# A change to a kernel

A Trainium2 kernel in raw Bass. Each change is traced through the code before it is run; then its result is given, and at the end why.

## The inputs

From the reference program:

~~~python
D_MODEL = 1024
BATCH = 1
SEQ = 256
DEPTH = 2
CHUNK = 64
D_POOL = D_MODEL // 4
POOL_WINDOWS = (2, 4, 8, 16)
N_POOL_GROUPS = len(POOL_WINDOWS)
POOL_GROUP = D_POOL // N_POOL_GROUPS
D_GMLP = 3 * D_MODEL // 8
GMLP_HEADS = 4
GMLP_HEAD_DIM = D_GMLP // GMLP_HEADS
GMLP_BLOCK = 128
D_CONV = D_MODEL - D_POOL - D_GMLP
CONV_WIDTH = 31
D_MIX = D_POOL + D_GMLP + D_CONV
D_IN = D_POOL + 2 * D_GMLP + 2 * D_CONV
D_FF = 2816
N_EXPERTS = 8
TOP_K = 2
D_FF_EXPERT = 3584
N_DENSE = (DEPTH + 1) // 2
N_MOE = DEPTH // 2
EPS = 1e-6
HEAD_DIM = 64
SWA_Q_HEADS = 8
SWA_KV_HEADS = 2
SWA_G = SWA_Q_HEADS // SWA_KV_HEADS
DSA_Q_HEADS = 8
DSA_KV_HEADS = 1
DSA_G = DSA_Q_HEADS // DSA_KV_HEADS
IDX_HEADS = 8
IDX_DIM = 32
TOPK_MAX = 256
WINDOW = 128
BLOCK = 128
ROPE_THETA = 10000.0
PLE_DIM = 256
MIX_WIDTH = (SWA_Q_HEADS + DSA_Q_HEADS) * HEAD_DIM
D_FF_2 = -(-(8 * D_MODEL) // (3 * 256)) * 256
DN_ALPHA = (2 * DEPTH) ** 0.25
DN_BETA = (8 * DEPTH) ** -0.25
LN_EPS = 1e-5
def setup_inputs(seed=0):
    out = dict(first_inputs(seed))
    for name, value in second_inputs(seed + 1).items():
        if name != "x":
            out[name + "_2"] = value
    return out
def setup_inputs(seed=0):
    import zlib
    import numpy as np
    out = dict(_drawn_inputs(seed))
    spreads = {}
    factors = {'attn_sinks_2': 8.0, 'idx_k_g_2': 8.0, 'idx_k_b_2': 8.0}
    for name, (base, spread) in spreads.items():
        noise = np.random.default_rng([zlib.crc32(name.encode()), seed]).standard_normal(out[name].shape)
        drawn = base * np.exp(spread * noise) if base else spread * noise
        out[name] = __import__('jax').numpy.asarray(drawn.astype(out[name].dtype))
    for name, factor in factors.items():
        out[name] = (out[name] * factor).astype(out[name].dtype)
    return out
~~~

## The kernel

This version passes the check below. Parts that the changes do not touch are left out, as marked.

~~~python
from contextlib import ExitStack
import numpy as np
import concourse.bass as bass
from concourse import mybir
P128 = 128
SEQ, D = 256, 1024
NB = SEQ // P128
KT = D // P128
DEPTH = 2
D_POOL, D_GM, D_CONV = 256, 384, 384
WINDOWS = (2, 4, 8, 16)
GROUP = D_POOL // len(WINDOWS)
GM_HEADS = 4
GM_HD = D_GM // GM_HEADS
CHUNK = 64
TAPS = 31
D_IN = D_POOL + 2 * D_GM + 2 * D_CONV
U0, V0 = D_POOL, D_POOL + D_GM
CV0, CG0 = V0 + D_GM, V0 + D_GM + D_CONV
D_FF, D_FF_E, EXPERTS = 2816, 3584, 8
EPS, LN_EPS = 1e-6, 1e-5
HD, Q_HEADS = 64, 8
IDX_HEADS, IDX_DIM = 8, 32
PLE = 256
TOPK = 64
ALPHA = (2 * DEPTH) ** 0.25
# ... lines 27 to 38 left out
R_N1, R_N2, R_DWB, R_LNG, R_LNB, R_PWB, R_PSC, R_DW = 0, 2, 4, 6, 8, 10, 12, 14
R_GMB = R_DW + DEPTH * TAPS
ROWS = R_GMB + DEPTH * GM_HEADS
def shape_constants():
    f32 = np.float32
    s = np.arange(SEQ)
    band = np.zeros((SEQ, len(WINDOWS), SEQ), f32)
    for g, w in enumerate(WINDOWS):
        inside = (s[:, None] <= s[None, :]) & (s[None, :] - s[:, None] < w)
        band[:, g] = inside / np.minimum(s + 1, w)[None, :].astype(f32) - np.eye(SEQ)
# ... lines 49 to 51 left out
    masks = np.stack([np.concatenate([older, causal], 1),
                      np.concatenate([np.zeros_like(causal), causal], 1)], 1).astype(f32)
    freq = np.concatenate([
        f32(10000.0) ** (-np.arange(h, dtype=f32) / f32(h)) for h in (HD // 2, IDX_DIM // 2)]).astype(f32)
    e = np.arange(EXPERTS)
    lower = (e[None, :] < e[:, None]).astype(f32).reshape(1, -1)
    moe = np.stack([i[:, None] < i[None, :], np.ones((P128, P128)), np.broadcast_to(i[None, :], (P128, P128))], 1).astype(f32)
    return {"c_ident": np.eye(P128, dtype=f32), "c_band": band, "c_masks": masks,
            "c_freq": freq.reshape(1, -1), "c_lower": lower, "c_moe": moe}
def build_program(nc, T):
# ... lines 62 to 66 left out
    with ctx:
        def sb(name, shape, dt=f32):
            return ctx.enter_context(nc.sbuf_tensor(name, shape, dt))
        def sem(name):
            return ctx.enter_context(nc.semaphore(name))
        def sb_rounded(name, shape):
            start = -(-nc.sbuf_base // 32) * 32
            wide = sb(name, shape)
            return wide, nc.alloc_sbuf_tensor_at(name + "_rounded", shape, f32r, offset=start)
        ident = sb("ident", [128, 128])
        band = sb("band", [128, NB, 4, SEQ])
        masks = sb("masks", [128, 2, 256])
        freq = sb("freq", [128, 48])
        lower = sb("lower", [128, EXPERTS, EXPERTS])
        parc = sb("parc", [128, KT, ROWS])
        router = sb("router", [128, KT, EXPERTS])
        poolw = sb("poolw", [128, DEPTH, 2, 128])
        wst = sb("wst", [128, DEPTH, GM_HEADS, 128])
        gmg = sb("gmg", [128, DEPTH, D_GM])
        sink = sb("sink", [128, DEPTH, Q_HEADS])
        ikg = sb("ikg", [128, DEPTH, IDX_DIM])
        ikb = sb("ikb", [128, DEPTH, IDX_DIM])
        pin = sb("pin", [128, NB, PLE])
        lnp = sb("lnp", [128, DEPTH, 4, D])
        lni = sb("lni", [128, 3, D])
        X = sb("X", [128, NB, D])
# ... lines 93 to 106 left out
        posi = sb("posi", [128, NB], mybir.dt.int32)
        SCR, SCRr = sb_rounded("SCR", [128, 16600])
        ps = ctx.enter_context(nc.psum_tensor("ps", [128, 8, 512], f32))
# ... lines 110 to 134 left out
        at = [0]
        def scr(n):
            at[0] += n
            assert at[0] <= 16600
            return SCR[:, at[0] - n:at[0]]
        def scr_r(n):
            at[0] += n
            return SCRr[:, at[0] - n:at[0]]
        Pm = scr(2 * D_IN).rearrange("p (b n) -> p b n", b=2)
        GH = scr(2 * D_CONV).rearrange("p (b n) -> p b n", b=2)
        CT = scr(3 * (SEQ + TAPS - 1)).rearrange("p (t n) -> p t n", t=3)
        ACC = scr(3 * SEQ).rearrange("p (t n) -> p t n", t=3)
        CN = scr(2 * D_CONV).rearrange("p (b n) -> p b n", b=2)
        HC = scr(3 * SEQ).rearrange("p (t n) -> p t n", t=3)
        GV = scr(2 * D_GM).rearrange("p (b n) -> p b n", b=2)
# ... lines 150 to 156 stand in the diff
        ang = scr(2 * 48).rearrange("p (b n) -> p b n", b=2)
        turn = scr(2 * 2 * 48).rearrange("p (c b n) -> p c b n", c=2, b=2)
        arg = scr(2 * 2 * 48).rearrange("p (c b n) -> p c b n", c=2, b=2)
        trig = scr(2 * 2 * 48).rearrange("p (c b n) -> p c b n", c=2, b=2)
        at[0] = 0
        UH, UL = [None, None], [None, None]
        for h in range(2):
            UH[h], UL[h] = scr_r(2048), scr_r(2048)
        DH, DL = scr_r(2048), scr_r(2048)
        XGH, XGL = (scr_r(KT * P128).rearrange("p (k n) -> p k n", k=KT) for _ in range(2))
        aTl = scr_r(2 * 2 * SEQ).rearrange("p (c f n) -> p c f n", c=2, f=2)
        xh = XNr[:, :, :].rearrange("p b n -> p (b n)").rearrange("p (k n) -> p k n", k=KT)
        xl = hTr[:, :, :]
        at[0] = 0
        OA, OD = scr(4096), scr(2048)
# ... lines 172 to 176 left out
        bandf = band[:, :, :, :].rearrange("p b w t -> p (b w t)")
# ... lines 178 to 182 left out
        at[0] = 0
        P2 = scr(2 * IN2).rearrange("p (b n) -> p b n", b=2)
        region = at[0]
# ... lines 186 to 189 left out
        at[0] = region
# ... lines 191 to 193 left out
        pt_om = at[0]
        PT = scr(2048).rearrange("p (k h q) -> p k h q", k=2, h=8)
        OM = scr(2048).rearrange("p (b n) -> p b n", b=2)
        at[0] = pt_om
# ... lines 198 to 201 left out
        at[0] = pt_om + 4096
# ... lines 203 to 207 left out
        at[0] = 12288
        SGP, PLEO = scr(2048), scr(2048)
        RL = XN[:, :, :].rearrange("p b n -> p (b n)")
        ident_loaded, x_loaded, par_loaded, mixer_loaded, attn_loaded, ln_loaded, pin_loaded = (
            sem(n) for n in ("ident_loaded", "x_loaded", "par_loaded", "mixer_loaded", "attn_loaded", "ln_loaded",
                             "pin_loaded"))
        zeroed = sem("zeroed")
# ... lines 215 to 218 left out
        par_psum, parc_ready, wst_psum, wst_ready = sem("par_psum"), sem("parc_ready"), sem("wst_psum"), sem("wst_ready")
        args_ready, trig_ready, rope_tables = sem("args_ready"), sem("trig_ready"), sem("rope_tables")
        std_ready, xn_ready, hT_psum, hT_ready = sem("std_ready"), sem("xn_ready"), sem("hT_psum"), sem("hT_ready")
        proj_psum, proj_evac = sem("proj_psum"), sem("proj_evac")
# ... lines 223 to 253 left out
        class Chain:
# ... lines 255 to 264 left out
            def enter(self, turn, per):
                self.outer.append((self.base, self.n))
                self.base, self.n = (self.base + self.n) + turn * per, 0
            def leave(self, per, turns):
                assert self.n == per, (self.n, per)
                self.base, self.n = self.outer.pop()
                self.n += per * turns
# ... lines 272 to 284 left out
        def _(sp):
            def cut(w, e, r0, rows, c0, n):
                return w[bass.ds(e, 1), bass.ds(r0, rows), bass.ds(c0, n)].rearrange("o (k p) n -> p (o k) n", p=128)
            def columns(slot, w, e, c0, n):
                dst = ringA[:, slot, 0:KT * n].rearrange("p (k n) -> p k n", k=KT)
                sp.dma_start(dst, cut(w, e, 0, D, c0, n)).then_inc(A_loaded[slot], 32)
            def gate_up(slot, wg, wu, e, cg, cu):
                dst = ringA[:, slot, :].rearrange("p (k u n) -> p k u n", k=KT, u=2)
                sp.dma_start(dst[:, :, 0, :], cut(wg, e, 0, D, cg, FN)).then_inc(A_loaded[slot], 16)
                sp.dma_start(dst[:, :, 1, :], cut(wu, e, 0, D, cu, FN)).then_inc(A_loaded[slot], 16)
            def rows(slot, w, e, r0):
                dst = ringD[:, slot, :].rearrange("p (k n) -> p k n", k=2)
                sp.dma_start(dst, cut(w, e, r0, FN, 0, D)).then_inc(D_loaded[slot], 16)
            def step_weights(wg, wu, wd, e, up0, s0, y, j):
                sp.wait_ge(u_ready[1], s0 + y - 1)
                gate_up(j, wg, wu, e, y * FN, y * FN + up0)
                down_rows(wd, e, s0, y - 2, (j + 1) % 2)
            def down_rows(wd, e, s0, y, slot):
                wait(sp, d_ready, s0 + y - 1)
                rows(slot, wd, e, y * FN)
            def feed_forward(wg, wu, wd, e, up0, s0, n):
                gate_up(1, wg, wu, e, FN, up0 + FN)
                step_weights(wg, wu, wd, e, up0, s0, 2, 0)
                step_weights(wg, wu, wd, e, up0, s0, 3, 1)
                with sp.Fori(2, n // 2) as i:
                    for j in range(2):
                        step_weights(wg, wu, wd, e, up0, s0, 2 * i + j, j)
                if n % 2:
# ... lines 313 to 319 stand in the diff
                        sp.wait_ge(proj_psum, 4 * l + c - 1)
                    elif l:
                        sp.wait_ge(u_ready[1], STEPS)
                    columns(c % 2, T["w_in"], l, D_IN - C1 * (c + 1), C1)
                if l:
                    sp.wait_ge(d_ready, STEPS)
                sp.dma_start(ringD[:, 0, 0:3 * D_CONV].rearrange("p (k n) -> p k n", k=3),
                             cut(T["conv_pw_w"], l, 0, D_CONV, 0, D_CONV)).then_inc(D_loaded[0], 16)
                for n in range(2):
                    sp.wait_ge(proj_psum, 4 * l + n + 3)
                    columns(n, T["w_out"], l, 512 * n, 512)
                if l == 0:
                    sp.wait_ge(mix_psum, 1)
                    gate_up(0, T["ffn_wg"], T["ffn_wu"], 0, 0, 0)
                    sp.wait_ge(mix_psum, 2)
                    feed_forward(T["ffn_wg"], T["ffn_wu"], T["ffn_wd"], 0, 0, 0, STEPS)
            EG, EU, ED = T["moe_wg"], T["moe_wu"], T["moe_wd"]
            sp.wait_ge(mix_psum, 3)
            gate_up(0, EG, EU, 0, 0, 0)
            sp.wait_ge(mix_psum, 4)
            gate_up(1, EG, EU, 0, FN, FN)
            def further_steps(e, s0):
                with sp.Fori(0, STEPS_E // 2 - 1) as i:
# ... lines 343 to 345 left out
            with sp.Fori(1, EXPERTS) as e:
                s0 = MOE_STEP0 + STEPS_E * e
                for j in range(2):
                    sp.wait_ge(u_ready[1], s0 + j - 1)
# ... lines 350 to 354 left out
            def second_block(r, e):
                with sp.Fori(0, STEPS_E) as i:
                    sp.wait_ge(ov_free, STEPS_E * r + i + 1)
                    dst = OA.rearrange("p (k u n) -> p k u n", k=KT, u=2)
                    sp.dma_start(dst[:, :, 0, :], cut(EG, e, 0, D, i * FN, FN)).then_inc(ov_loaded, 16)
                    sp.dma_start(dst[:, :, 1, :], cut(EU, e, 0, D, i * FN, FN)).then_inc(ov_loaded, 16)
                    sp.dma_start(OD.rearrange("p (k n) -> p k n", k=2), cut(ED, e, i * FN, FN, 0, D)).then_inc(ov_loaded, 16)
            overflowing(sp, second_block)
            with sp.Fori(0, DEPTH) as l:
                q = l + 2
                s0 = B2_STEP0 + STEPS * l
                sp.wait_ge(u_ready[1], s0)
                for c in range(4):
                    if c >= 2:
                        sp.wait_ge(proj_psum, 4 * q + c - 1)
                    columns(c % 2, T["w_in_2"], l, C2 * c, C2)
                sp.wait_ge(d_ready, s0)
                rows(0, T["w_pp_2"], l, 0)
                sp.dma_start(pin[:, :, :], T["p_2"][bass.ds(l, 1), 0, :, :].rearrange("o (b p) n -> p (o b) n", p=128)
                             ).then_inc(pin_loaded, 16)
                for n in range(2):
                    sp.wait_ge(proj_psum, 4 * q + n + 3)
                    columns(n, T["w_o_2"], l, 512 * n, 512)
                for n in range(2):
                    sp.wait_ge(mix_psum, 2 * q + n + 1)
                    columns(n, T["w_pg_2"], l, 512 * n, 512)
                sp.wait_ge(pg_psum, 2 * l + 1)
                gate_up(0, T["w_gu_2"], T["w_gu_2"], l, 0, D_FF)
                sp.wait_ge(pp_psum, l + 1)
                feed_forward(T["w_gu_2"], T["w_gu_2"], T["w_down_2"], l, D_FF, s0, STEPS)
            sp.wait_ge(xln_ready, 1 + 2 * DEPTH)
            sp.dma_start(T["out"].rearrange("o (b p) d -> p (o b) d", p=128), X[:, :, :]).then_inc(stored, 16)
            sp.wait_ge(stored, 16)
        @block.tensor
        def _(pe):
            mm = nc.tensor.matmul
            def tr(out, in_, n=128):
                return nc.tensor.transpose(out, in_, ident[0:n, 0:n])
            def slotA(slot, n):
                return ringA[:, slot, 0:KT * n].rearrange("p (k n) -> p k n", k=KT)
            def to_features(t, src):
                for k in range(KT):
                    for b in range(NB):
                        c = (k % 2) * SEQ + b * 128
                        m = tr(ps[:, k // 2, c:c + 128], src[:, b, k * 128:(k + 1) * 128])
# ... lines 400 to 437 left out
            def turn_act(s, par_, blocks=NB):
                pe.wait_ge(act_ready, s + 1)
                for f in range(2):
                    for b in range(blocks):
                        c = f * SEQ + b * 128
                        m = tr(ps[:, 2 * par_, c:c + 128], am[:, par_, b, f * 128:(f + 1) * 128])
                m.then_inc(aT_psum, 1)
            def down(s, par_, first=False, last=False, blocks=NB):
                pe.wait_ge(aT_ready, s + 1)
                pe.wait_ge(d_ready, s + 1)
                for f in range(2):
                    for n in range(2):
                        for b in range(blocks):
                            lhs = [part[:, par_, f, b * 128:(b + 1) * 128] for part in (aT, aTl)]
                            m = parts(ps[:, 4 + 2 * b + n, :], slice(1024 * f + 512 * n, 1024 * f + 512 * n + 512), lhs,
                                      (DH, DL), first and f == 0, last and f == 1)
                m.then_inc(down_done, 1)
            pe.wait_ge(ident_loaded, 16)
            pe.wait_ge(par_loaded, 16 * 9)
# ... lines 457 to 469 stand in the diff
                up(s0, 0, False)
                up(s0 + 1, 1, False)
                turn_act(s0, 0)
                up(s0 + 2, 0)
                turn_act(s0 + 1, 1)
                down(s0, 0, first=True)
                with pe.Fori(0, (n - 3) // 2) as i:
                    s = s0 + 2 * i + 3
                    up(s, 1)
                    turn_act(s - 1, 0)
                    down(s - 2, 1)
                    up(s + 1, 0)
                    turn_act(s, 1)
                    down(s - 1, 0)
                s = s0 + n
                turn_act(s - 1, 0)
                down(s - 2, 1)
                down(s - 1, 0, last=True)
            a_base = [(0, 0), (9, 8)]
            for l in range(DEPTH):
                pe.wait_ge(xn_ready, 2 * (2 * l + 1))
                to_features(2 * l, XN)
# ... lines 492 to 497 stand in the diff
                        c = (t % 2) * SEQ + b * 128
                        m = tr(ps[:, t // 2, c:c + 128], GH[:, b, t * 128:(t + 1) * 128])
# ... lines 500 to 505 stand in the diff
                               band[:, b, 2 * g:2 * g + 2, :], start=(b == 0), stop=(b == NB - 1))
                m.then_inc(pool1_psum, 1)
                pe.wait_ge(gv_ready, l + 1)
                for b in range(NB):
                    for h in range(GM_HEADS):
                        m = mm(ps[:, 4 + b, h * GM_HD:(h + 1) * GM_HD], wst[:, l, h, :],
                               GV[:, b, h * GM_HD:(h + 1) * GM_HD], start=True, stop=True)
                m.then_inc(z_psum, 1)
                pe.wait_ge(yt_ready, 4 * (l + 1))
                for g in range(2):
                    m = mm(ps[:, 2, g * SEQ:(g + 1) * SEQ], poolw[:, l, g, :], YT[:, g, :], start=True, stop=True)
                m.then_inc(pool2_psum, 1)
                pe.wait_ge(yb_ready, l + 1)
                for t in range(3):
                    for b in range(NB):
                        c = (t % 2) * SEQ + b * 128
                        m = tr(ps[:, 6 + t // 2, c:c + 128], YB[:, b, t * 128:(t + 1) * 128])
# ... lines 523 to 527 left out
                for b in range(NB):
                    for t in range(3):
                        m = tr(ps[:, b, t * 128:(t + 1) * 128], ACC[:, t, b * 128:(b + 1) * 128])
                m.then_inc(cl_psum, 1)
                pe.wait_ge(cn_ready, l + 1)
                for t in range(3):
                    for b in range(NB):
                        c = (t % 2) * SEQ + b * 128
                        m = tr(ps[:, 2 + t // 2, c:c + 128], CN[:, b, t * 128:(t + 1) * 128])
# ... lines 537 to 539 left out
                pw = ringD[:, 0, 0:3 * D_CONV].rearrange("p (k n) -> p k n", k=3)
# ... lines 541 to 552 left out
            pe.wait_ge(attn_loaded, 16 * 8)
            for b in range(NB):
                for k in range(KT):
                    m = mm(ps[:, 4, b * EXPERTS:(b + 1) * EXPERTS], hT[:, k, b * 128:(b + 1) * 128], router[:, k, :],
# ... lines 557 to 575 left out
            def turn_gates(src, done):
                for b in range(NB):
                    m = tr(ps[:, 1, b * 128:(b + 1) * 128], src[:, b, :])
# ... lines 579 to 635 left out
            def second_block(r, e):
# ... lines 637 to 641 left out
                with pe.Fori(0, STEPS_E) as i:
# ... lines 643 to 649 left out
                    for f in range(2):
                        m = tr(ps[:, 2, f * 128:(f + 1) * 128], am[:, 0, 0, f * 128:(f + 1) * 128])
# ... lines 652 to 661 left out
            with pe.Fori(0, DEPTH) as l:
# ... lines 663 to 665 left out
                to_features(2 * l + 4, X)
# ... lines 667 to 672 left out
                for t in range(14):
                    for b in range(NB):
                        c = (t % 2) * SEQ + b * 128
                        m = tr(ps[:, t // 2, c:c + 128], flat[t][:, b].rearrange("p u d -> p (u d)"))
# ... lines 677 to 680 left out
                for b in range(NB):
# ... lines 682 to 703 left out
                    for kind, S, expd, vcol in ((0, Sswa, swa_exp, lambda h: VA + HD * (h // 4)),
# ... lines 705 to 707 left out
                        for g in range(2 * (b + 1)):
# ... lines 709 to 711 left out
                            for h in range(h0, h0 + 4):
                                m = tr(ps[:, 4 + g % 2, (h - h0) * 128:(h - h0 + 1) * 128],
# ... lines 714 to 723 left out
                for t in range(KT):
                    for b in range(NB):
                        c = (t % 2) * SEQ + b * 128
                        m = tr(ps[:, t // 2, c:c + 128], OM[:, b, t * 128:(t + 1) * 128])
# ... lines 728 to 734 left out
                for k in range(2):
                    for b in range(NB):
                        c = k * SEQ + b * 128
                        m = tr(ps[:, 0, c:c + 128], pin[:, b, k * 128:(k + 1) * 128])
# ... lines 739 to 741 left out
                to_features(2 * l + 5, X)
# ... lines 743 to 755 left out
        def _(pool):
            TTn = nc.gpsimd.tensor_tensor
            nc.gpsimd.memset(par, 0.0).then_inc(zeroed, 1)
            nc.gpsimd.memset(poolw[:, :, :, :], 0.0).then_inc(zeroed, 1)
            nc.gpsimd.memset(CT[:, :, 0:TAPS - 1], 0.0).then_inc(zeroed, 1)
            nc.gpsimd.memset(wst[:, :, :, 0:64], 0.0).then_inc(zeroed, 1)
            nc.gpsimd.memset(eps1, EPS).then_inc(zeroed, 1)
            nc.gpsimd.memset(eps2, LN_EPS).then_inc(zeroed, 1)
            pool.wait_ge(mixer_loaded, 16 * 5)
            for l in range(DEPTH):
                if l:
                    pool.wait_ge(x_ready, 2 * l)
                    nc.gpsimd.memset(CT[:, :, 0:TAPS - 1], 0.0).then_inc(zeroed, 1)
                pool.wait_ge(gn_ready, 2 * (l + 1))
                TTn(GV, GV, gmg[:, l, :].unsqueeze(1).broadcast_to([128, NB, D_GM]), ALU.mult).then_inc(gv_ready, 1)
# ... lines 771 to 776 left out
            with pool.Fori(0, DEPTH) as l:
# ... lines 778 to 780 left out
                def over(table, n, d):
                    return table[:, :, :].unsqueeze(2).broadcast_to([128, NB, n, d])
                TTn(RQI, heads(QI, 8, 32), over(cosI, 8, 32), ALU.mult).then_inc(cos_part, 1)
                TTn(RQ[:, :, 0:8, :], heads(QA, 8, HD), over(cosA, 8, HD), ALU.mult).then_inc(cos_part, 1)
                TTn(RQ[:, :, 8:16, :], heads(QB, 8, HD), over(cosA, 8, HD), ALU.mult).then_inc(cos_part, 1)
                for k, c0 in ((0, KA), (1, KA + HD), (2, KB)):
                    TTn(RK[:, :, k, :, :], P2[:, :, c0:c0 + HD].unsqueeze(2).broadcast_to([128, NB, 2, HD]),
                        over(cosA, 2, HD), ALU.mult).then_inc(cos_part, 1)
        @block.scalar
        def _(act):
            fn = nc.scalar.activation
            chain = Chain(act, act_chain)
            def load(dst, src, s):
                act.dma_start(dst, src).then_inc(s, 16)
# ... lines 795 to 821 stand in the diff
                chain.wait()
                fn(std, ss, ACT.Sqrt, scale=1.0 / D, bias=eps1).then_inc(std_ready, 1)
            def features(t, gain):
                for k in range(4):
                    act.wait_ge(hT_psum, 4 * t + k // 2 + 1)
                    src = ps[:, k // 2, (k % 2) * SEQ:(k % 2 + 1) * SEQ]
                    fn(hT[:, k, :], src, ACT.Copy, scale=1.0 if gain is None else gain(k)).then_inc(hT_ready, 1)
            def silu(s, par_, blocks):
                act.wait_ge(gu_psum, s + 1)
                wait(act, act_ready, s - 1)
                fn(sil[:, par_, 0:blocks, :], ps[:, 2 * par_:2 * par_ + blocks, 0:FN], ACT.Silu).then_inc(silu_ready, 1)
            def split_up(s, par_, use, h):
                if h == 0:
                    act.wait_ge(A_loaded[par_], 32 * use)
                wait(act, (u0_used, gu_psum)[h], s)
                fn(UH[h], ringA[:, par_, 2048 * h:2048 * h + 2048], ACT.Copy).then_inc(u_hi[h], 1)
            def split_down(s, par_, use):
# ... lines 839 to 841 left out
                fn(DH, ringD[:, slot, :], ACT.Copy).then_inc(d_hi, 1)
            def split_act(s, par_, blocks=NB):
                act.wait_ge(aT_psum, s + 1)
                wait(act, down_done, s - 1)
                fn(aT[:, par_, :, 0:128 * blocks],
                   ps[:, 2 * par_, :].rearrange("p (f n) -> p f n", f=2)[:, :, 0:128 * blocks], ACT.Copy).then_inc(aT_hi, 1)
# ... lines 848 to 859 left out
            def split_stream(t, turn):
                for h in range(2):
                    act.wait_ge(hT_ready, 8 * t + 8)
                    fn(xh[:, 4 * h:4 * h + 4, :], hT[:, 4 * h:4 * h + 4, :], ACT.Copy).then_inc(xs_hi, 1)
# ... lines 864 to 876 left out
            def tokens_out(e):
                act.wait_ge(xg_psum, e + 1)
                for h in range(2):
                    fn(XGH[:, 4 * h:4 * h + 4, :].rearrange("p k n -> p (k n)"), ps[:, 6 + h, :],
                       ACT.Copy).then_inc(xg_hi, 1)
            def output_out(s):
                act.wait_ge(down_done, s)
                fn(YE.rearrange("p (n c) -> p n c", n=2), ps[:, 4:6, :], ACT.Copy).then_inc(ye_ready, 1)
            def expert(e, s, first=False, last=False):
# ... lines 886 to 888 left out
                    step(s + 2 * i + 1, 1, a0 + i + 2, d1 + i + 1, 1)
                step(s, 0, a1 + 1, None if first else d0, 1)
                step(s + 1, 1, a0 + 2, d1 + 1, 1)
                if not first:
                    output_out(s)
                pair(1)
                act.wait_ge(gt_psum, e + 1)
                fn(GT, ps[:, 1, 0:SEQ], ACT.Copy).then_inc(gt_ready, 1)
                with act.Fori(2, STEPS_E // 2 - 1) as i:
                    pair(i)
                i = STEPS_E // 2 - 1
                step(s + 2 * i, 0, a1 + i + 1, d0 + i, 1)
                step(s + 2 * i + 1, 1, None if last else a0 + i + 2, d1 + i + 1, 1, None if last else lambda: tokens_out(e + 1))
# ... lines 902 to 918 stand in the diff
                    act.wait_ge(x_ready, 2)
                    rms(2)
                features(2 * l, lambda k: parc[:, k, R_N1 + l:R_N1 + l + 1])
                def cols(c):
# ... lines 923 to 928 stand in the diff
                evac_proj(l, 2, cols(2))
                act.wait_ge(proj_evac, 4 * l + 3)
                for b in range(NB):
                    chain.then(fn(GV[:, b, :], Pm[:, b, V0:V0 + D_GM], ACT.Square, accum_out=gm_ss[:, b:b + 1]))
                chain.wait()
                fn(gm_std, gm_ss, ACT.Sqrt, scale=1.0 / D_GM, bias=eps1).then_inc(gm_std_ready, 1)
                act.wait_ge(gluT_psum, l + 1)
                fn(CT[:, 0:2, TAPS - 1:], ps[:, 0, :].rearrange("p (t n) -> p t n", t=2), ACT.Copy).then_inc(ct_ready, 1)
                fn(CT[:, 2, TAPS - 1:], ps[:, 1, 0:SEQ], ACT.Copy).then_inc(ct_ready, 1)
                act.wait_ge(gm_rstd_ready, l + 1)
                for b in range(NB):
                    fn(GV[:, b, :], Pm[:, b, V0:V0 + D_GM], ACT.Copy, scale=gm_rstd[:, b:b + 1]).then_inc(gn_ready, 1)
                evac_proj(l, 3, cols(3))
                act.wait_ge(pool1_psum, l + 1)
                for g in range(2):
                    for h in range(2):
# ... lines 945 to 950 stand in the diff
                        load(lnp[:, :, k, :], rep(T[n]), ln_loaded)
                else:
                    load(bandf[:, 0:3 * P128].rearrange("p (k n) -> p k n", k=3), T["c_moe"], moe_loaded)
                    load(gain2, rep(T["norm2_g"][l]), moe_loaded)
                act.wait_ge(z_psum, l + 1)
                for b in range(NB):
                    for h in range(GM_HEADS):
                        c = slice(h * GM_HD, (h + 1) * GM_HD)
                        r = R_GMB + l * GM_HEADS + h
                        fn(YB[:, b, c], ps[:, 4 + b, c], ACT.Identity, bias=parc[:, 0, r:r + 1]).then_inc(zb_ready, 1)
                act.wait_ge(pool2_psum, l + 1)
                for g in range(2):
                    fn(MT[:, g, :], ps[:, 2, g * SEQ:(g + 1) * SEQ], ACT.Copy,
                       scale=parc[:, g, R_PSC + l:R_PSC + l + 1]).then_inc(mt_ready, 1)
                act.wait_ge(ybT_psum, l + 1)
                fn(MT[:, 2:4, :], ps[:, 6, :].rearrange("p (t n) -> p t n", t=2), ACT.Copy).then_inc(mt_ready, 1)
                fn(MT[:, 4, :], ps[:, 7, 0:SEQ], ACT.Copy).then_inc(mt_ready, 1)
# ... lines 968 to 970 left out
                for t in range(3):
                    fn(HC[:, t, :], ps[:, 2 + t // 2, (t % 2) * SEQ:(t % 2 + 1) * SEQ], ACT.Silu,
                       scale=parc[:, t, R_LNG + l:R_LNG + l + 1], bias=parc[:, t, R_LNB + l:R_LNB + l + 1]).then_inc(hc_ready, 1)
                act.wait_ge(pw_psum, l + 1)
                for d in range(3):
                    fn(MT[:, 5 + d, :], ps[:, d // 2, (d % 2) * SEQ:(d % 2 + 1) * SEQ], ACT.Identity,
                       bias=parc[:, d, R_PWB + l:R_PWB + l + 1]).then_inc(mt_ready, 1)
# ... lines 978 to 982 left out
                features(2 * l + 1, lambda k: parc[:, k, R_N2 + l:R_N2 + l + 1])
# ... lines 984 to 999 left out
            def second_block(r, e):
                act.wait_ge(ov_xg_psum, 2 * r + 2)
                fn(OX.rearrange("p (c k) n -> p c (k n)", c=2), ps[:, 6:8, :], ACT.Copy).then_inc(ov_xg, 1)
                fn(GT, ps[:, 1, 0:SEQ], ACT.Copy).then_inc(ov_xg, 1)
                with act.Fori(0, STEPS_E) as i:
# ... lines 1005 to 1008 left out
                    fn(OT, ps[:, 2, 0:256].rearrange("p (f n) -> p f n", f=2), ACT.Copy).then_inc(ov_aT, 1)
# ... lines 1010 to 1016 left out
            with act.Fori(0, DEPTH) as l:
# ... lines 1018 to 1022 left out
                for i in range(0, 7, 2):
                    act.wait_ge(qkT_psum, 7 * l + i + 1)
                    fn(TT[:, 2 * i:2 * i + 2, :].rearrange("p t n -> p (t n)"), ps[:, i, :], ACT.Copy).then_inc(qkT_act, 1)
                for b in range(NB):
# ... lines 1027 to 1029 left out
                    for kind, S, scored, nm, den, done in ((0, Sswa, swa_scored, swa_nm, swa_den, swa_exp),
# ... lines 1031 to 1038 left out
                        for g in range(2 * (b + 1)):
                            act.wait_ge(pt_psum, g0 + g + 1)
                            h0 = 4 * (g % 2)
                            fn(PT[:, g // 2, h0:h0 + 4, :].rearrange("p h q -> p (h q)"), ps[:, 4 + g % 2, :],
                               ACT.Copy).then_inc(pt_ready, 1)
                for i in range(2):
                    act.wait_ge(omT_psum, 4 * l + i + 1)
                    fn(MT2[:, 2 * i:2 * i + 2, :].rearrange("p t n -> p (t n)"), ps[:, i, :], ACT.Copy).then_inc(mt2_act, 1)
                act.wait_ge(pT_psum, l + 1)
                fn(PPT.rearrange("p k n -> p (k n)"), ps[:, 0, :], ACT.Copy).then_inc(pT_ready, 1)
# ... lines 1049 to 1059 left out
        def _(dve):
# ... lines 1061 to 1070 left out
            def rope_angles():
                dve.wait_ge(attn_loaded, 16 * 8)
                link(V.tensor_copy(posf, posi[:, :]))
                for b in range(NB):
                    then(V.tensor_scalar(ang[:, b, :], freq[:, :], posf[:, b:b + 1], None, ALU.mult))
                chain.wait()
                for c in range(2):
                    then(V.tensor_scalar(turn[:, c], ang, 1.0 / TURN, 0.25 * c, ALU.mult, ALU.add))
                chain.wait()
                link(V.tensor_scalar(turn, turn, MAGIC, MAGIC, ALU.add, ALU.subtract))
                for c in range(2):
                    then(V.scalar_tensor_tensor(arg[:, c], turn[:, c], -T1_, ang, ALU.mult, ALU.add))
                chain.wait()
                for part in (T2_, T3_):
                    link(V.scalar_tensor_tensor(arg, turn, -part, arg, ALU.mult, ALU.add))
                link(V.tensor_scalar(arg[:, 1], arg[:, 1], np.pi / 2, None, ALU.add))
                V.tensor_scalar(arg, arg, PI, -PI, ALU.min, ALU.max).then_inc(args_ready, 1)
            def normed(t):
                dve.wait_ge(std_ready, t + 1)
                link(V.reciprocal(rstd, std))
                for b in range(NB):
                    V.tensor_scalar(XN[:, b, :], X[:, b, :], rstd[:, b:b + 1], None, ALU.mult).then_inc(xn_ready, 1)
            def features(t, gain):
                for k in range(4, KT):
                    dve.wait_ge(hT_psum, 4 * t + k // 2 + 1)
                    src = ps[:, k // 2, (k % 2) * SEQ:(k % 2 + 1) * SEQ]
                    if gain is None:
                        ins = V.tensor_copy(hT[:, k, :], src)
                    else:
                        ins = V.tensor_scalar(hT[:, k, :], src, gain(k), None, ALU.mult)
# ... lines 1101 to 1142 left out
                    step(s0 + 2 * i + 1, 1)
                step(s0 + STEPS - 1, 0, ahead=False)
                split_act(s0 + STEPS - 1, 0)
                split_down(s0 + STEPS - 1, 0)
            def add_down(done, gate=None):
                for b in range(NB):
                    src = psf[:, 2048 + 1024 * b:3072 + 1024 * b]
                    if gate is None:
                        ins = V.tensor_tensor(X[:, b, :], X[:, b, :], src, ALU.add)
                    else:
                        ins = V.scalar_tensor_tensor(X[:, b, :], src, gate(b), X[:, b, :], ALU.mult, ALU.add)
                    done(b, ins)
            for l in range(DEPTH):
                normed(2 * l)
# ... lines 1157 to 1164 stand in the diff
                V.reciprocal(gm_rstd, gm_std).then_inc(gm_rstd_ready, 1)
                dve.wait_ge(ct_ready, 2 * (l + 1))
                dve.wait_ge(zeroed, 6 + l)
                for t in range(3):
                    then(V.tensor_scalar(ACC[:, t, :], CT[:, t, 0:SEQ], parc[:, t, R_DW + TAPS * l:R_DW + TAPS * l + 1],
                                         parc[:, t, R_DWB + l:R_DWB + l + 1], ALU.mult, ALU.add))
                with dve.Fori(0, TAPS - 2) as i:
                    chain.enter(i, 3)
                    for t in range(3):
                        chain.wait(back=2)
                        then(V.scalar_tensor_tensor(ACC[:, t, :], CT[:, t, bass.ds(i + 1, SEQ)],
                                                    parc[:, t, bass.ds(i + R_DW + TAPS * l + 1, 1)], ACC[:, t, :],
                                                    ALU.mult, ALU.add))
                chain.leave(3, TAPS - 2)
                for t in range(3):
                    chain.wait(back=2 - t)
                    V.scalar_tensor_tensor(ACC[:, t, :], CT[:, t, TAPS - 1:TAPS - 1 + SEQ],
                                           parc[:, t, R_DW + TAPS * l + TAPS - 1:R_DW + TAPS * l + TAPS], ACC[:, t, :],
                                           ALU.mult, ALU.add).then_inc(conv_ready, 1)
                dve.wait_ge(cl_psum, l + 1)
                for b in range(NB):
                    then(V.bn_stats(bst[:, b, 0, :], ps[:, b, 0:D_CONV]))
                chain.wait()
                for b in range(NB):
                    ins = V.bn_aggr(mv[:, b, :], bst[:, b, 0, :])
                ins.then_inc(cl_var, 1)
                dve.wait_ge(cl_std, l + 1)
                link(V.reciprocal(lrstd, lstd))
                for b in range(NB):
# ... lines 1194 to 1199 stand in the diff
                        x = X[:, b, 512 * n:512 * n + 512]
                        ins = V.tensor_tensor(x, x, ps[:, 4 + 2 * b + n, :], ALU.add)
                ins.then_inc(x_ready, 1)
                dve.wait_ge(x_ready, 2 * l + 1)
                normed(2 * l + 1)
                for h in range(2):
                    split_up((0, MOE_STEP0)[l], 0, h)
                features(2 * l + 1, lambda k: parc[:, k, R_N2 + l:R_N2 + l + 1])
                if l == 0:
                    split_stream(0)
                    feed_forward(0)
                    dve.wait_ge(down_done, STEPS)
                    add_down(lambda b, ins: ins.then_inc(x_ready, 1) if b else None)
# ... lines 1213 to 1221 left out
            then(V.tensor_reduce(gmax, logit, AX.X, ALU.max))
            for b in range(NB):
# ... lines 1224 to 1229 left out
                link(V.tensor_tensor(ties, ties, lower[:, :, :], ALU.mult))
                link(V.tensor_tensor(beats, beats, ties, ALU.add))
                link(V.tensor_reduce(rank[:, b, :], beats, AX.X, ALU.add))
# ... lines 1233 to 1237 left out
            link(V.tensor_reduce(gden, gexp, AX.X, ALU.add))
# ... lines 1239 to 1249 left out
            then(V.tensor_reduce(over_list[:, 0:1], over_flag, AX.X, ALU.add))
            link(V.tensor_tensor(over_pairs, lower[:, :, :], over_flag.unsqueeze(1).broadcast_to([128, EXPERTS, EXPERTS]), ALU.mult))
            link(V.tensor_reduce(over_rank, over_pairs, AX.X, ALU.add))
# ... lines 1253 to 1257 left out
            link(V.tensor_reduce(over_list[:, 1:], over_pick, AX.X, ALU.add))
# ... lines 1259 to 1264 left out
            def add_scattered():
                for b, n, bank in ((0, 0, 1), (0, 1, 3), (1, 0, 6), (1, 1, 7)):
                    x = X[:, b, n * 512:(n + 1) * 512]
# ... lines 1268 to 1331 left out
            def layer_norm(i, g, b_):
                for b in range(NB):
                    for c in range(2):
                        then(V.bn_stats(bst[:, b, c, :], X[:, b, 512 * c:512 * c + 512]))
# ... lines 1336 to 1342 left out
                for b in range(NB):
                    then(V.scalar_tensor_tensor(X[:, b, :], X[:, b, :], mv[:, b, 0:1], g, ALU.subtract, ALU.mult))
                chain.wait()
                for b in range(NB):
                    ins = V.scalar_tensor_tensor(X[:, b, :], X[:, b, :], lrstd[:, b:b + 1], b_, ALU.mult, ALU.add)
# ... lines 1348 to 1351 left out
            for b in range(NB):
                then(V.scalar_tensor_tensor(X[:, b, :], X[:, b, :], rstd[:, b:b + 1], lni[:, 0, :], ALU.mult, ALU.mult))
# ... lines 1354 to 1356 left out
            with dve.Fori(0, DEPTH) as l:
# ... lines 1358 to 1387 left out
                link(V.tensor_tensor(KN, KN, both(ikg[:, bass.ds(l, 1), :]), ALU.mult))
                link(V.tensor_tensor(KN, KN, both(ikb[:, bass.ds(l, 1), :]), ALU.add))
# ... lines 1390 to 1409 left out
                for b in range(NB):
                    nk = 128 * (b + 1)
                    causal = masks[:, 1, 256 - nk:256]
# ... lines 1413 to 1418 left out
                    link(V.scalar_tensor_tensor(S, per_head(psf[:, 2048:2048 + 8 * nk]), HD ** -0.5,
                                                bias(masks[:, 0, 256 - nk:256]), ALU.mult, ALU.add))
                    link(V.tensor_reduce(swa_m, S, AX.X, ALU.max))
                    snk = sink[:, bass.ds(l, 1), :].rearrange("p o (a t) -> p (o t) a", t=2)
# ... lines 1423 to 1446 left out
                    link(V.tensor_reduce(dsa_m, S, AX.X, ALU.max))
# ... lines 1448 to 1461 left out
                for n in range(2):
                    dve.wait_ge(mix_psum, 2 * l + n + 5)
                    for b in range(NB):
                        x = X[:, b, 512 * n:512 * n + 512]
# ... lines 1466 to 1476 left out
                xf = X[:, :, :].rearrange("p b n -> p (b n)")
# ... lines 1478 to 1488 left out
            chain.leave(PER_LAYER, DEPTH)
OUT_SHAPE = (1, SEQ, D)
def kernel(**inputs):
# ... lines 1492 to 1496 left out
    T = {n: nc.dram_tensor(f"in_{n}", a.shape, mybir.dt.from_np(a.dtype), kind="ExternalInput").ap()
         for n, a in arrays.items()}
    T["out"] = nc.dram_tensor("out", OUT_SHAPE, mybir.dt.float32, kind="ExternalOutput").ap()
    build_program(nc, {n: t[0] if n.startswith("moe_") and n != "moe_router" else t for n, t in T.items()})
    run = run_bass_kernel_spmd(nc, [{f"in_{n}": a for n, a in arrays.items()}], core_ids=[0])
    return run.results[0]["out"]
~~~

## The check

Each version is built for the chip and then run in the instruction-level simulator with its race detector on. The run must end, and the outputs must be finite and agree with the reference within bounds. A version can fail by a data race, a semaphore race, a deadlock, NaN or inf, wrong values, a read of memory that it has not written, or a refusal by the build. The simulator fills memory that was never written with NaN and refuses most reads of bytes that still belong to an earlier tile.

## Change 1, to the kernel above

~~~diff
--- before.py
+++ after.py
@@ -150,7 +150,7 @@
         YB = scr(2 * D_GM).rearrange("p (b n) -> p b n", b=2)
         YT = scr(2 * SEQ).rearrange("p (t n) -> p t n", t=2)
         MT = scr(KT * SEQ).rearrange("p (t n) -> p t n", t=KT)
-        at[0] = 0
+        at[0] = 12000
         par = scr(D)
         wsr = scr(DEPTH * GM_HEADS * 128).rearrange("p (l h n) -> p l h n", l=DEPTH, h=GM_HEADS)
         at[0] = 15360
@@ -313,7 +313,15 @@
                     step_weights(wg, wu, wd, e, up0, s0, n - 1, 0)
                 down_rows(wd, e, s0, n - 2, (n - 1) % 2)
                 down_rows(wd, e, s0, n - 1, n % 2)
-            sp.dma_start(X[:, :, :], T["x"].rearrange("o (b p) d -> p (o b) d", p=128)).then_inc(x_loaded, 16)
+            def load(dst, src, s):
+                sp.dma_start(dst, src).then_inc(s, 16)
+            load(X[:, :, :], T["x"].rearrange("o (b p) d -> p (o b) d", p=128), x_loaded)
+            sp.wait_ge(zeroed, 6)
+            for r, n in ((R_N1, "norm1_g"), (R_N2, "norm2_g"), (R_DWB, "conv_dw_b"), (R_LNG, "conv_ln_g"),
+                         (R_LNB, "conv_ln_b"), (R_PWB, "conv_pw_b"), (R_PSC, "pool_scale")):
+                load(par[r:r + DEPTH, 0:T[n].shape[1]], T[n], par_loaded)
+            load(par[R_DW:R_DW + DEPTH * TAPS, 0:D_CONV], T["conv_dw_w"].rearrange("l t c -> (l t) c"), par_loaded)
+            load(par[R_GMB:ROWS, 0:128], T["gm_b"].rearrange("l h i -> (l h) i"), par_loaded)
             for l in range(DEPTH):
                 for c in range(4):
                     if c >= 2:
@@ -457,13 +465,7 @@
             for k in range(KT):
                 m = tr(ps[:, k // 4, (k % 4) * 128:(k % 4) * 128 + ROWS], par[0:ROWS, k * 128:(k + 1) * 128], ROWS)
             m.then_inc(par_psum, 1)
-            pe.wait_ge(mixer_loaded, 16 * 5)
-            for l in range(DEPTH):
-                for h in range(GM_HEADS):
-                    m = tr(ps[:, 2 + l, h * 128:(h + 1) * 128], wsr[:, l, h, :])
-            m.then_inc(wst_psum, 1)
             pe.wait_ge(parc_ready, 2)
-            pe.wait_ge(wst_ready, 2)
             def pipeline(s0, turn):
                 n = STEPS
                 pe.wait_ge(xs_ready, 2 * turn + 2)
@@ -492,6 +494,12 @@
                 a0, a1 = a_base[l]
                 for c in range(3):
                     project(l, c, C1, (a0, a1)[c % 2] + c // 2 + 1)
+                    if l + c == 0:
+                        pe.wait_ge(mixer_loaded, 16 * 5)
+                        for d in range(DEPTH):
+                            for h in range(GM_HEADS):
+                                m = tr(ps[:, 2 + d, h * 128:(h + 1) * 128], wsr[:, d, h, :])
+                        m.then_inc(wst_psum, 1)
                 pe.wait_ge(glu_ready, l + 1)
                 for t in range(3):
                     for b in range(NB):
@@ -500,6 +508,7 @@
                 m.then_inc(gluT_psum, 1)
                 project(l, 3, C1, a1 + 2)
                 pe.wait_ge(proj_evac, 4 * l + 4)
+                pe.wait_ge(wst_ready, 2)
                 for g in range(2):
                     for b in range(NB):
                         m = mm(ps[:, 2 + g, :], Pm[:, b, g * 128:(g + 1) * 128],
@@ -795,27 +804,6 @@
             def rep(ap):
                 return ap.partition_broadcast(128)
             load(ident[:, :], T["c_ident"], ident_loaded)
-            act.wait_ge(zeroed, 6)
-            for r, n in ((R_N1, "norm1_g"), (R_N2, "norm2_g"), (R_DWB, "conv_dw_b"), (R_LNG, "conv_ln_g"),
-                         (R_LNB, "conv_ln_b"), (R_PWB, "conv_pw_b"), (R_PSC, "pool_scale")):
-                load(par[r:r + DEPTH, 0:T[n].shape[1]], T[n], par_loaded)
-            load(par[R_DW:R_DW + DEPTH * TAPS, 0:D_CONV], T["conv_dw_w"].rearrange("l t c -> (l t) c"), par_loaded)
-            load(par[R_GMB:ROWS, 0:128], T["gm_b"].rearrange("l h i -> (l h) i"), par_loaded)
-            load(wsr, T["gm_ws"].rearrange("l h i j -> i l h j"), mixer_loaded)
-            for g in range(2):
-                load(poolw[64 * g:64 * g + 64, :, :, 64 * g:64 * g + 64],
-                     T["pool_w"].rearrange("l (r g) c d -> g c l r d", g=2)[g], mixer_loaded)
-            load(gmg[:, :, :], rep(T["gm_norm_g"]), mixer_loaded)
-            load(band[:, :, :, :], T["c_band"].rearrange("(b p) w t -> p b w t", p=128), mixer_loaded)
-            load(masks[:, :, :], T["c_masks"], attn_loaded)
-            load(freq[:, :], rep(T["c_freq"][0]), attn_loaded)
-            load(lower[:, :, :].rearrange("p a b -> p (a b)"), rep(T["c_lower"][0]), attn_loaded)
-            with nc.allow_non_contiguous_dma(reason="256 positions, one per partition"):
-                load(posi[:, :], T["positions_2"].rearrange("o (b p) -> p (o b)", p=128), attn_loaded)
-            load(sink[:, :, :], rep(T["attn_sinks_2"]), attn_loaded)
-            load(ikg[:, :, :], rep(T["idx_k_g_2"]), attn_loaded)
-            load(ikb[:, :, :], rep(T["idx_k_b_2"]), attn_loaded)
-            load(router[:, :, :], T["moe_router"][0].rearrange("(k p) e -> p k e", p=128), attn_loaded)
             def rms(t):
                 for b in range(NB):
                     chain.then(fn(XN[:, b, :], X[:, b, :], ACT.Square, accum_out=ss[:, b:b + 1]))
@@ -902,17 +890,19 @@
             def evac_proj(q, c, dst):
                 act.wait_ge(proj_psum, 4 * q + c + 1)
                 fn(dst, ps[:, 4 + 2 * (c % 2):6 + 2 * (c % 2), 0:dst.shape[2]], ACT.Copy).then_inc(proj_evac, 1)
+            act.wait_ge(zeroed, 6)
             act.wait_ge(x_loaded, 16)
             rms(0)
+            load(wsr, T["gm_ws"].rearrange("l h i j -> i l h j"), mixer_loaded)
+            for g in range(2):
+                load(poolw[64 * g:64 * g + 64, :, :, 64 * g:64 * g + 64],
+                     T["pool_w"].rearrange("l (r g) c d -> g c l r d", g=2)[g], mixer_loaded)
+            load(gmg[:, :, :], rep(T["gm_norm_g"]), mixer_loaded)
+            load(band[:, :, :, :], T["c_band"].rearrange("(b p) w t -> p b w t", p=128), mixer_loaded)
             act.wait_ge(par_psum, 1)
             for g in range(2):
                 fn(parc[:, 4 * g:4 * g + 4, :], ps[:, g, :].rearrange("p (k n) -> p k n", k=4)[:, :, 0:ROWS],
                    ACT.Copy).then_inc(parc_ready, 1)
-            act.wait_ge(wst_psum, 1)
-            raw = ps[:, 2:4, :].rearrange("p l (h i) -> p (l h) i", h=GM_HEADS)
-            wsf = wst[:, :, :, :].rearrange("p l h i -> p (l h) i")
-            fn(wsf[0:64, :, :], raw[0:64, :, :], ACT.Copy).then_inc(wst_ready, 1)
-            fn(wsf[64:128, :, 64:128], raw[64:128, :, 64:128], ACT.Copy).then_inc(wst_ready, 1)
             act.wait_ge(parc_ready, 2)
             for l in range(DEPTH):
                 if l:
@@ -923,6 +913,12 @@
                     c0 = D_IN - C1 * (c + 1)
                     return Pm[:, :, c0:c0 + C1]
                 evac_proj(l, 0, cols(0))
+                if l == 0:
+                    act.wait_ge(wst_psum, 1)
+                    raw = ps[:, 2:4, :].rearrange("p l (h i) -> p (l h) i", h=GM_HEADS)
+                    wsf = wst[:, :, :, :].rearrange("p l h i -> p (l h) i")
+                    fn(wsf[0:64, :, :], raw[0:64, :, :], ACT.Copy).then_inc(wst_ready, 1)
+                    fn(wsf[64:128, :, 64:128], raw[64:128, :, 64:128], ACT.Copy).then_inc(wst_ready, 1)
                 evac_proj(l, 1, cols(1))
                 act.wait_ge(proj_evac, 4 * l + 2)
                 fn(GH, Pm[:, :, CG0:CG0 + D_CONV], ACT.Sigmoid).then_inc(sg_ready, 1)
@@ -945,6 +941,15 @@
                         r = slice(64 * h, 64 * h + 64)
                         fn(YT[r, g, :], ps[r, 2 + g, h * SEQ:(h + 1) * SEQ], ACT.Copy).then_inc(yt_ready, 1)
                 if l == 0:
+                    load(masks[:, :, :], T["c_masks"], attn_loaded)
+                    load(freq[:, :], rep(T["c_freq"][0]), attn_loaded)
+                    load(lower[:, :, :].rearrange("p a b -> p (a b)"), rep(T["c_lower"][0]), attn_loaded)
+                    with nc.allow_non_contiguous_dma(reason="256 positions, one per partition"):
+                        load(posi[:, :], T["positions_2"].rearrange("o (b p) -> p (o b)", p=128), attn_loaded)
+                    load(sink[:, :, :], rep(T["attn_sinks_2"]), attn_loaded)
+                    load(ikg[:, :, :], rep(T["idx_k_g_2"]), attn_loaded)
+                    load(ikb[:, :, :], rep(T["idx_k_b_2"]), attn_loaded)
+                    load(router[:, :, :], T["moe_router"][0].rearrange("(k p) e -> p k e", p=128), attn_loaded)
                     for k, n in enumerate(("final_g", "ln_in_g_2", "ln_in_b_2")):
                         load(lni[:, k, :], rep(T[n]), ln_loaded)
                     for k, n in enumerate(("ln1_g_2", "ln1_b_2", "ln2_g_2", "ln2_b_2")):
@@ -1157,8 +1162,6 @@
                 if l == 0:
                     dve.wait_ge(parc_ready, 2)
                 features(2 * l, lambda k: parc[:, k, R_N1 + l:R_N1 + l + 1])
-                if l == 0:
-                    rope_angles()
                 dve.wait_ge(sg_ready, l + 1)
                 V.tensor_tensor(GH, GH, Pm[:, :, CV0:CV0 + D_CONV], ALU.mult).then_inc(glu_ready, 1)
                 dve.wait_ge(gm_std_ready, l + 1)
@@ -1194,6 +1197,8 @@
                     ins = V.tensor_scalar(CN[:, b, :], ps[:, b, 0:D_CONV], mv[:, b, 0:1], lrstd[:, b:b + 1],
                                           ALU.subtract, ALU.mult)
                 ins.then_inc(cn_ready, 1)
+                if l == 0:
+                    rope_angles()
                 for n in range(2):
                     dve.wait_ge(mix_psum, 2 * l + n + 1)
                     for b in range(NB):
~~~

### Trace

1. Hunks, in diff order.
 - Scratch layout: `par` and `wsr` move from `at[0] = 0` to 12000.
 - SP: a local `load`; the X load, `sp.wait_ge(zeroed, 6)`, then nine `par` loads that increment `par_loaded`.
 - PE prologue: the `mixer_loaded` wait, the eight `wsr` transposes (banks 2, 3) and the `wst_ready` wait are removed.
 - PE layer loop: the transposes reappear after `project(0, 0)`. `pe.wait_ge(wst_ready, 2)` now precedes the pool1 matmuls.
 - ACT head: `zeroed` wait, `par`, mixer and attention loads are removed.
 - ACT: `zeroed` wait before `rms(0)`, five mixer loads after it, and the `wst` evacuation moved behind `evac_proj(0, 0)`.
 - ACT: eight `attn_loaded` loads after the YT copies of layer 0.
 - DVE: `rope_angles()` moves from before the `sg_ready` wait to after `cn_ready`.

2. Layout in fp32 columns. Pm 0–3584 (D_IN = 1792), GH to 4352, CT to 5210 (3*286), ACC to 5978, CN to 6746, HC to 7514, GV to 8282, YB to 9050, YT to 9562, MT to 11610. `par` is 12000–13024 and `wsr` 13024–14048 (2*4*128 = 1024). `ang`, `turn`, `arg`, `trig` occupy 15360–16032. Nothing of the mixer touches `par` or `wsr` now, and the old overlap with Pm is gone. All of it is below 16600.

3. Does the feed-forward overlay hit `par` or `wsr`? UH/UL fill 0–8192, DH 8192–10240, DL 10240–12288, XGH to 13312, XGL to 14336, aTl to 15360. DL overlaps `par`, XGH both, XGL `wsr`. The last reader of `par` is the PE transpose before `m.then_inc(par_psum, 1)`. ACT waits `par_psum` 1 and then increments `parc_ready`, and DVE waits `parc_ready` 2 before its first features. DL is written only in the feed-forward, much later on DVE. The last reader of `wsr` precedes `wst_psum`, which ACT waits for in layer 0; pool1 on PE waits `wst_ready` 2, and DVE reaches the feed-forward only through `mix_psum` from PE. XGH and XGL are later still. Ordered. SGP and PLEO at 12288 belong to the second block.

4. Are the `par` loads ordered after the memset? Pool issues six increments of `zeroed`: par, poolw, CT, wst, eps1, eps2. The seventh comes only under `if l:` after `x_ready` 2, which lies downstream of `par_loaded`. So 6 needs all six memsets, for SP and ACT alike. Loads on `par_loaded`: 7 + 1 + 1 = 9, and PE waits `16 * 9`, the full total. Completion order among the DMAs does not matter, since the Trainium skill's DMA page says only the full count means the data has landed, and this wait takes the full count of all nine.

5. Rows written: R_PSC + 2 = 14, 62 tap rows to 76, 8 gm rows to 84 = ROWS. The columns beyond each short load hold the memset's zeros. No unwritten byte is transposed.

6. ACT head. `rms(0)` reads X after `x_loaded` 16 and `eps1` after `zeroed` 6. The `poolw` loads write over the Pool memset, and they follow the same `zeroed` wait on ACT. Mixer loads: wsr, two poolw, gmg, band = 5, matching `16 * 5` on PE and Pool. Their issue precedes `act.wait_ge(par_psum, 1)`, so PE's later wait for them cannot depend on itself.

7. PSUM in the prologue. `par` transposes fill banks 0 and 1. PE waits `parc_ready` 2, so ACT has evacuated them before `to_features` writes banks 0–3. Banks 2 and 3 have no earlier user now, so dropping the `wst_ready` wait there exposes nothing.

8. Can the moved transposes overwrite banks 2 and 3 while DVE still reads features k = 4..7 there? `project` is left out at its definition. It contracts over all of `hT`, whose k = 4..7 are written by the very DVE reads of banks 2 and 3; `project(0, 0)` must consume them, so PE has to have waited for those copies. Its result lands in banks 4 and 5, as `evac_proj` shows with `4 + 2 * (c % 2)`. The transposes follow it on the same queue.

9. Who next writes banks 2 and 3? Between the transposes and pool1 PE does project 1 (banks 6, 7), project 2 (banks 4, 5), the GLU transposes (`t // 2`, banks 0, 1) and project 3 (6, 7). Then `pe.wait_ge(wst_ready, 2)` precedes the writes to `ps[:, 2 + g, :]`. Both ACT copies of `raw` have finished. The z matmuls, reading `wst`, come later too. In layer 1 the value 2 is already met and nothing rewrites `wst`.

10. Does ACT's new wait form a cycle? ACT: `evac_proj(0, 0)` needs `proj_psum` 1, then `wst_psum` 1. PE reaches `wst_psum` after project 0 and the mixer loads only. PE then does project 1, and project 2 needs the evacuation of bank 4 that ACT has already done. SP waits `proj_psum` 1 and 2 for columns 2 and 3. No cycle. The `wst` memset of columns 0:64 is ordered before ACT's copies by `zeroed` 6.

11. Attention loads: masks, freq, lower, posi, sink, ikg, ikb, router = 8, matching `16 * 8`. ACT issues them after `pool1_psum` 1 and the YT copies. Does DVE need any of them earlier? The printed DVE code before `cn_ready` reads X, PSUM, CT, ACC, parc, GH, Pm and statistics. `rope_angles` opens with `dve.wait_ge(attn_loaded, 16 * 8)`. PE's router matmul has its own wait. `lower`, `masks`, `sink` are read by DVE after `rope_angles`.

12. Deadlock through `rope_angles`? DVE stops for `attn_loaded` after `cn_ready`. ACT issued those loads before its z evacuation, with no DVE condition except earlier ones. Where ACT waits `args_ready` is left out. Before `cn_ready` DVE needs `cl_std`, so an ACT wait for `args_ready` ahead of that would hang. The only unprinted ACT lines in that stretch are 968–970, three lines which must hold the `cl_var` wait, the square root giving `cl_std`, and the wait for the CN transposes before HC. That fills them. A wait in 978–982 or later is met, since DVE does `rope_angles` before `mix_psum`.

13. Does the chain count survive the move? `link` and `then` count at build time; `chain.enter` takes `self.base + self.n`, so fewer earlier links shift base consistently. The convolution's first `wait(back=2)` refers to its own three `then` calls. `rope_angles` reads only posi, freq and its own results, each behind a link or `chain.wait()`. `ang` to `arg`, 15360 upward, lie above aTl's end at 15360, so feed-forward writes cannot meet them or a late Sin read.

14. Legality: the `par` DMAs go SP to SBUF without cast. The moved copies keep their operands. `load` in SP is a separate local of that function, and loop name `d` in PE collides with nothing printed.

15. Weighing. The riskiest new access is PE's write of banks 2 and 3 after `project(0, 0)`. Its front is closed by the need for `hT` in that projection, its back by `pe.wait_ge(wst_ready, 2)`. The remaining doubt is the unprinted place of the `args_ready` wait and the unprinted waits inside `project`. The forecast is that the version passes.

Verdict before the run: it passes the check (chance of passing: 90 in 100).

### Result

The version passed the check.

## Why change 1 passed

A near version failed with a data race:

~~~text
RaceCondition: Single-core race (core 0)
WRITE(SCR) without proper synchronization with prior op READ(SCR) which is PE instruction #43, but this WRITE is only synchronized with PE instructions through #40.
Prior Instruction I-724 :  PE Matmult out=[dt.float32@ps_set+1280:[[4096, 128], [1, 128]]] in=[dt.float32@ident_set:[[128, 128], [1, 128]], dt.float32@SCR_set+1280:[[16600, 128], [1, 128]]] start_tensor_calc=True stop_tensor_calc=True is_transpose=True tile_size=(128, 128) tile_position=(0, 0) 
[cut]
~~~

From that version to this one:

~~~diff
--- before.py
+++ after.py
@@ -151,5 +151,5 @@
         YT = scr(2 * SEQ).rearrange("p (t n) -> p t n", t=2)
         MT = scr(KT * SEQ).rearrange("p (t n) -> p t n", t=KT)
-        at[0] = 0
+        at[0] = 12000
         par = scr(D)
         wsr = scr(DEPTH * GM_HEADS * 128).rearrange("p (l h n) -> p l h n", l=DEPTH, h=GM_HEADS)
~~~

The place where it could most easily have broken is the scratch space under the moved `wsr` transposes. They now follow `project(0, 0)`, while ACT runs `evac_proj(l, 0, cols(0))` after `proj_psum` alone and waits `wst_psum` only afterwards. So nothing orders that write of `Pm` after the reads of `wsr`; separate bytes must do it. `at[0] = 12000` gives `wsr` columns 13024–14048, above `MT`, which ends at 11610.

The near version has `at[0] = 0`, so `wsr` lies at 1024–2048 inside `Pm`. The message names a PE transpose reading `SCR_set+1280` into `ps_set+1280`: that is `wsr[:, 0, 2, :]`, columns 1280–1407, into bank 2. The write is not named. It is likely the ACT copy into `cols(0)`: four equal chunks of `D_IN` = 1792 make C1 448 (its definition is not printed), so block 0 gets 1344–1791. h = 2 is then the first transpose to overlap, which fits #43 against a write synchronized only through #40.

The kernel before the change was safe at offset 0: PE transposed in its prologue, and ACT passed `act.wait_ge(wst_psum, 1)` before any evacuation into `Pm`.

The rule, that an overlapping write must wait for the read, comes from the message; the offsets come from the code.

The trace in hindsight. Step 2 decided it: its layout sum, recounted, puts `par` and `wsr` above every mixer buffer. It did not say that the moved transposes make this separation necessary, and step 15 named banks 2 and 3 instead. Steps 8 and 10 rest on the left-out body of `project`, step 12 guesses what lines 968–970 hold, and step 13 rests on the left-out `Chain` methods. The simulator pass settles those doubts for this simulated program: no race, hang or wrong chain count appeared. A chip was not run.

To carry over. When reads of a scratch buffer move later, past the first write of a buffer overlaid on it, check that either a wait still orders that write after the reads or the two column ranges are disjoint.
